# A change to a kernel

A Trainium2 kernel in raw Bass. Each change is traced through the code before it is run; then its result is given, and at the end why.

## The inputs

From the reference program:

~~~python
D_MODEL = 1024
BATCH = 1
SEQ = 256
DEPTH = 1
CHUNK = 64
CONV_WIDTH = 1024
CONV_K = 3
SSM_WIDTH = 512
SSM_GROUP = 16
SSM_GROUPS = SSM_WIDTH // SSM_GROUP
SSM_STATE = 64
DT_MIN = 1e-3
DT_MAX = 1e-1
N_BRANCHES = 2
IN_COLS = 3 * CONV_WIDTH + SSM_WIDTH + N_BRANCHES * D_MODEL
N_EXPERT_GROUPS = 4
EXPERTS_PER_GROUP = 8
N_EXPERTS = N_EXPERT_GROUPS * EXPERTS_PER_GROUP
EXPERT_FF = 512
TOP_K_INNER = 2
EPS = 1e-6
kernel_name = "hybrid_conv_s5_hiermoe_block"
_drawn_inputs = setup_inputs
def setup_inputs(seed: int = 0) -> dict:
    key = jax.random.key(seed)
    ks = jax.random.split(key, 24)
    f32 = jnp.float32
    nrm = lambda k, shape, scale: jax.random.normal(k, shape, f32) * scale
    L_, D = DEPTH, D_MODEL
    G, N, H = SSM_GROUPS, SSM_STATE, SSM_GROUP
    return {
        "x": nrm(ks[0], (BATCH, SEQ, D), 1.0),
        "norm_mix": 1.0 + nrm(ks[1], (L_, D), 0.01),
        "w_in": nrm(ks[2], (L_, D, IN_COLS), D ** -0.5),
        "conv_w": nrm(ks[3], (L_, CONV_K, 1, CONV_WIDTH), CONV_K ** -0.5),
        "conv_b": nrm(ks[4], (L_, CONV_WIDTH), 0.01),
        "w_conv_out": nrm(ks[5], (L_, CONV_WIDTH, D), CONV_WIDTH ** -0.5),
        "ssm_a_re": -0.5 + nrm(ks[6], (L_, G, N), 0.01),
        "ssm_a_im": jnp.pi * jnp.arange(N, dtype=f32)[None, None, :] + nrm(ks[7], (L_, G, N), 0.01),
        "ssm_log_dt": jax.random.uniform(ks[8], (L_, G), f32, math.log(DT_MIN), math.log(DT_MAX)),
        "ssm_b_re": nrm(ks[9], (L_, G, N, H), (2 * H) ** -0.5),
        "ssm_b_im": nrm(ks[10], (L_, G, N, H), (2 * H) ** -0.5),
        "ssm_c_re": nrm(ks[11], (L_, G, H, N), (2 * N) ** -0.5),
        "ssm_c_im": nrm(ks[12], (L_, G, H, N), (2 * N) ** -0.5),
        "ssm_d": nrm(ks[13], (L_, SSM_WIDTH), 1.0),
        "w_glu_a": nrm(ks[14], (L_, SSM_WIDTH, D), SSM_WIDTH ** -0.5),
        "w_glu_b": nrm(ks[15], (L_, SSM_WIDTH, D), SSM_WIDTH ** -0.5),
        "gate_bias": nrm(ks[16], (L_, N_BRANCHES, D), 0.01),
        "w_o": nrm(ks[17], (L_, D, D), D ** -0.5),
        "norm_ffn": 1.0 + nrm(ks[18], (L_, D), 0.01),
        "w_route_group": nrm(ks[19], (L_, D, N_EXPERT_GROUPS), D ** -0.5),
        "b_route_group": nrm(ks[20], (L_, N_EXPERT_GROUPS), 0.01),
        "w_route_expert": nrm(ks[21], (L_, D, N_EXPERTS), D ** -0.5),
        "b_route_expert": nrm(ks[22], (L_, N_EXPERTS), 0.01),
        "w_gate": nrm(jax.random.fold_in(ks[23], 0), (L_, N_EXPERTS, D, EXPERT_FF), D ** -0.5),
        "w_up": nrm(jax.random.fold_in(ks[23], 1), (L_, N_EXPERTS, D, EXPERT_FF), D ** -0.5),
        "w_down": nrm(jax.random.fold_in(ks[23], 2), (L_, N_EXPERTS, EXPERT_FF, D), EXPERT_FF ** -0.5),
        "norm_final": 1.0 + nrm(jax.random.fold_in(ks[23], 3), (D,), 0.01),
    }
def setup_inputs(seed=0):
    import zlib
    import numpy as np
    out = dict(_drawn_inputs(seed))
    spreads = {}
    factors = {'conv_b': 3.541,
     'ssm_a_re': 64.0,
     'ssm_log_dt': 16.452,
     'ssm_b_re': 25.32,
     'ssm_b_im': 17.075,
     'ssm_c_im': 12.059,
     'gate_bias': 8.0,
     'norm_ffn': 2.712,
     'b_route_group': 3.612,
     'b_route_expert': 8.0,
     'norm_final': 34.49,
     'ssm_a_im': 4.196,
     'ssm_c_re': 8.0}
    for name, (base, spread) in spreads.items():
        noise = np.random.default_rng([zlib.crc32(name.encode()), seed]).standard_normal(out[name].shape)
        drawn = base * np.exp(spread * noise) if base else spread * noise
        out[name] = __import__('jax').numpy.asarray(drawn.astype(out[name].dtype))
    for name, factor in factors.items():
        out[name] = (out[name] * factor).astype(out[name].dtype)
    return out
~~~

## The kernel

This version passes the check below. Parts that the changes do not touch are left out, as marked.

~~~python
from contextlib import ExitStack
import concourse.bass as bass
from concourse import mybir
D = 1024
T = 256
P = 128
KD = D // P
TB = T // P
SSM = 512
YB = SSM // P
GROUPS, STATE, GH = 32, 64, 16
ST = GROUPS * STATE // P
NEG, EG, NE = 4, 8, 32
FF = 512
KF = FF // P
EPS = 1e-6
UNIT = 4096
RING = 8
MIX_UNITS = 17
SLOTS = 32
PACK = P // SLOTS
PACKS = NE // PACK
PACK_UNITS = 12
ROUND_UNITS = PACKS * PACK_UNITS
BODY_PACKS = 2
BODY_UNITS = BODY_PACKS * PACK_UNITS
BODIES = PACKS // BODY_PACKS
ROUNDS = T // SLOTS
UNSELECTED = 1.0e4
TWO_PI = 6.283185307179586
PI_HI, PI_MID = 6.28125, 0.0019350051879882812
PI_LO = TWO_PI - PI_HI - PI_MID
ROUNDER = 12582912.0
PI_CLAMP = 3.1415925
EULER = 2.718281828459045
MASKED = -1.0e30
R_GMIX, R_CONVW, R_CONVB, R_GATEB, R_SSMD, R_ARE, R_AIM, N_ROWS = 0, 8, 32, 40, 56, 60, 76, 92
EVEN_BANKS, ODD_BANKS = (0, 1, 4, 5), (2, 3, 6, 7)
N_MAIN = 48
S5_LAG = 2
def mixer_schedule():
    order, step = [], 0
    for g in range(N_MAIN):
        order.append(("main", g))
        if g >= 4 and g % 2 == 0 and step < ST + S5_LAG:
            order.append(("s5", step))
            step += 1
    while step < ST + S5_LAG:
        order.append(("s5", step))
        step += 1
    return order
def block_kernel(nc, x_in, norm_mix, w_in, conv_w, conv_b, w_conv_out, a_re, a_im, log_dt, b_re, b_im,
# ... lines 53 to 57 left out
    ALU = mybir.AluOpType
    ACT = mybir.ActivationFunctionType
    AX = mybir.AxisListType
    SCHEDULE = mixer_schedule()
    ctx = ExitStack()
    with ctx:
        def sb(name, shape, dt=f32):
            return ctx.enter_context(nc.sbuf_tensor(name, shape, dt))
        def sem(name):
            return ctx.enter_context(nc.semaphore(name))
        ring = sb("ring", [P, RING, UNIT])
        hT = sb("hT", [P, KD, T])
        rows = sb("rows", [N_ROWS, P])
        cols = sb("cols", [P, 128])
        logdt_row = sb("logdt_row", [1, GROUPS])
        ident = sb("ident", [P, P])
        ones = sb("ones", [P, P])
        s5c = sb("s5c", [P, 16, ST])
        dt_t = sb("dt_t", [P, ST])
        eul = sb("eul", [P, ST])
        par_i = sb("par_i", [P, 1], i32)
        par = sb("par", [P, 2])
        sprod = sb("sprod", [P, 2, 2, T])
        lowT = sb("lowT", [P, 2, ST, 16])
        highT = sb("highT", [P, 2, ST, 16])
        ptmp = sb("ptmp", [P, 2, ST, 8])
        xs = sb("xs", [P, 2, T])
        v_sb = sb("v_sb", [P, 2, T + 2])
        ct = sb("ct", [P, 2, T])
        gate = sb("gate", [P, 2, T])
        stat = sb("stat", [P, 12])
        halfneg = sb("halfneg", [P, 2])
        wr = sb("wr", [P, KD, NEG + NE])
        br = sb("br", [P, NEG + NE])
        rs = sb("rs", [P, 16, TB])
        iota = sb("iota", [P, NE])
        slot_no = sb("slot_no", [P, SLOTS])
        member = sb("member", [P, TB, NE], bf16)
        upper16 = sb("upper16", [P, P], bf16)
        ones16 = sb("ones16", [P, P], bf16)
        cnt_f = sb("cnt_f", [P, 1])
        most = sb("most", [P, 1], i32)
        def region(name, n):
            flat = sb(name, [P, n])
            def view(at, *shape):
                size = 1
                for d in shape:
                    size *= d
                assert at + size <= n
                names = "abcd"[:len(shape)]
                form = f"p ({' '.join(names)}) -> p {' '.join(names)}"
                return flat[:, at:at + size].rearrange(form, **dict(zip(names, shape)))
            return view
        x_region = region("x_region", TB * D)
        x_sb = x_region(0, TB, D)
        rtmp = x_region(0, 4, T)
        turned = x_region(4 * T, 2, 2, T)
        h2_region = region("h2_region", TB * D)
        zb = h2_region(0, 2, ST, 2 * GH)
        zc = h2_region(D, 2, YB, 2, STATE)
        s_sb = h2_region(0, 4, 2, T)
        h2 = h2_region(0, TB, KD, P)
        m_region = region("m_region", KD * T)
        xn = m_region(0, TB, D)
        mixed = m_region(0, KD, T)
        y_sb = m_region(0, D)
        actT = m_region(D, KF, P)
        z_region = region("z_region", KD * T)
        bld = z_region(0, 2, ST, GH)
        btmp = z_region(512, 4, ST, GH)
        cld = z_region(1536, 2, YB, STATE)
        z_sb = z_region(0, KD, T)
        xT = z_region(0, KD, P)
        silu = z_region(1024, FF)
        act_sb = z_region(1536, KF, P)
        u_region = region("u_region", D)
        uT = u_region(0, YB, T)
        g_ffn = u_region(0, D)
        y_region = region("y_region", D)
        yT = y_region(0, YB, T)
        g_fin = y_region(0, D)
        bt_region = region("bt_region", YB * 2 * P)
        BT = bt_region(0, YB, 2, P)
        rt = bt_region(0, TB, 12, NE)
        ct_region = region("ct_region", 2 * YB * P)
        CT = ct_region(0, 2, YB, P)
        sel = ct_region(0, TB, PACK, SLOTS)
        wsel = ct_region(256, TB, PACK, SLOTS)
        weight = ct_region(576, TB, NE)
        rank = ct_region(640, TB, NE)
        wselT = ct_region(704, TB, P)
        rot_region = region("rot_region", UNIT)
        rot = rot_region(0, 2, 2, 4, T)
        extra = rot_region(0, UNIT)
        bank = [ctx.enter_context(nc.psum_tensor(f"bank{i}", [P, 512], f32)) for i in range(8)]
        loaded = [sem(f"loaded{i}") for i in range(RING)]
        extra_in = sem("extra_in")
        units_used = sem("units_used")
        x_in_s = [sem(f"x_in{i}") for i in range(TB)]
        rows_in = sem("rows_in")
        b_in = sem("b_in")
        c_in = sem("c_in")
        route_in = sem("route_in")
        ffn_in = sem("ffn_in")
        fin_in = sem("fin_in")
        consts = sem("consts")
        pool_step = sem("pool_step")
        act_step = sem("act_step")
        dve_step = sem("dve_step")
        sumsq = sem("sumsq")
        meansq = sem("meansq")
        rstd = sem("rstd")
        xn_ready = sem("xn_ready")
        cols_psum = sem("cols_psum")
        cols_ready = sem("cols_ready")
# ... lines 173 to 194 left out
        q_used = sem("q_used")
# ... lines 196 to 198 left out
        xs_ready = sem("xs_ready")
        z_ready = sem("z_ready")
        ya_psum = sem("ya_psum")
# ... lines 202 to 225 left out
        wselT_psum = sem("wselT_psum")
        wselT_ready = sem("wselT_ready")
        xT_act = sem("xT_act")
        xT_dve = sem("xT_dve")
        up_psum = sem("up_psum")
        silu_ready = sem("silu_ready")
        act_ready = sem("act_ready")
        actT_psum = sem("actT_psum")
        actT_ready = sem("actT_ready")
        down_psum = sem("down_psum")
        y_act = sem("y_act")
        y_dve = sem("y_dve")
        slots_moved = sem("slots_moved")
        moe_psum = sem("moe_psum")
        fg_ready = sem("fg_ready")
        out_act = sem("out_act")
        out_dve = sem("out_dve")
        stored = sem("stored")
        SKIPPED = MIX_UNITS % RING
        def mix_slot(u):
            return ring[:, u % RING, :]
        def mix_loaded(eng, u):
            eng.wait_ge(loaded[u % RING], 16 * (u // RING + 1))
        def w8(u):
            return mix_slot(u).rearrange("p (k n) -> p k n", k=KD)
        def w4(u):
            return mix_slot(u).rearrange("p (k n) -> p k n", k=4)
        U_U, U_XBC, U_CO, U_GA, U_GB, U_GLUB, U_GLUA, U_WO = 0, 1, 7, 9, 11, 13, 14, 15
        def psum_half(i):
            return bank[i // 2][:, (i % 2) * T:(i % 2) * T + T]
        def scaled_half(b, h):
            half = slice(512 * h, 512 * h + 512)
            return (h2[:, b, :, 64 * h:64 * h + 64].rearrange("p k q -> p q k"),
                    x_sb[:, b, half].rearrange("p (q k) -> p q k", k=KD),
                    g_ffn[:, half].rearrange("p (q k) -> p q k", k=KD))
        block = ctx.enter_context(nc.Block())
        @block.sync
        def _(sp):
            def in_cols(c0):
                return w_in[0].rearrange("(k p) n -> p k n", p=P)[:, :, c0:c0 + 512]
            xbc = [in_cols(part * D + half * 512) for half in range(2) for part in range(3)]
            co = w_conv_out[0].rearrange("(k p) n -> p k n", p=P)
# ... lines 268 to 273 left out
            for r, n, src in ((R_GMIX, KD, norm_mix[0]), (R_CONVW, 3 * KD, conv_w[0].rearrange("a b c -> (a b c)")),
                              (R_CONVB, KD, conv_b[0]), (R_GATEB, 2 * KD, gate_bias[0].rearrange("a c -> (a c)")),
                              (R_SSMD, YB, ssm_d[0]), (R_ARE, ST, a_re[0].rearrange("g n -> (g n)")),
                              (R_AIM, ST, a_im[0].rearrange("g n -> (g n)"))):
                sp.dma_start(rows[r:r + n, :], src.rearrange("(r c) -> r c", c=P)).then_inc(rows_in, 16)
            sp.dma_start(logdt_row[:], log_dt[0:1, :]).then_inc(rows_in, 16)
            for u, src in enumerate(sources):
                if u == 1:
                    for i, part in enumerate((b_re, b_im)):
                        sp.dma_start(bld[:, i], part[0].rearrange("(t g) n h -> (g n) t h", g=2)).then_inc(b_in, 16)
                    for i, part in enumerate((c_re, c_im)):
                        sp.dma_start(cld[:, i], part[0].rearrange("(b g) h n -> (g h) b n", g=8)).then_inc(c_in, 16)
                if u == 5:
                    sp.dma_start(wr[:, :, 0:NEG], w_rg[0].rearrange("(p k) n -> p k n", p=P)).then_inc(route_in, 16)
                    sp.dma_start(wr[:, :, NEG:], w_re[0].rearrange("(p k) n -> p k n", p=P)).then_inc(route_in, 16)
                    sp.dma_start(br[:, 0:NEG], b_rg.to_broadcast([P, NEG])).then_inc(route_in, 16)
                    sp.dma_start(br[:, NEG:], b_re_.to_broadcast([P, NE])).then_inc(route_in, 16)
                if u >= RING:
                    sp.wait_ge(units_used, u - RING + 1)
                sp.dma_start(mix_slot(u).rearrange("p (k n) -> p k n", k=src.shape[1]), src).then_inc(loaded[u % RING], 16)
            gate_v = w_gate[0].rearrange("e (p k) n -> p e (k n)", p=P)
            up_v = w_up[0].rearrange("e (p k) n -> p e (k n)", p=P)
            down_v = w_down[0].rearrange("e (p c) n -> p e (c n)", p=P)
            def load_round(used_base):
                with sp.Fori(0, BODIES) as it:
                    for v in range(BODY_UNITS):
                        pk, w = v // PACK_UNITS, v % PACK_UNITS
                        slot = (MIX_UNITS + v) % RING
                        dst, landed = (extra, extra_in) if v == 0 else (ring[:, slot, :], loaded[slot])
                        first = it * (BODY_PACKS * PACK) + pk * PACK
                        sp.wait_ge(units_used, used_base + it * BODY_UNITS + (v + MIX_UNITS - RING + 1))
                        if w < 8:
                            view = gate_v if w % 2 == 0 else up_v
                            src = view[:, bass.ds(first, PACK), (w // 2) * 1024:(w // 2 + 1) * 1024]
                        else:
                            src = down_v[:, bass.ds(first, PACK), (w - 8) * D:(w - 7) * D]
                        sp.dma_start(dst.rearrange("p (e n) -> p e n", e=PACK), src).then_inc(landed, 16)
            sp.wait_ge(s_ready, ST)
            load_round(0)
            sp.wait_ge(most_ready, 1)
            most_r = sp.value_load(most[0:1, 0:1], min_val=0, max_val=T)
            with sp.Fori(1, ROUNDS) as rnd:
                with sp.If(most_r > rnd * SLOTS):
                    load_round(rnd * ROUND_UNITS)
            for b, done in ((1, out_dve), (0, out_act)):
                sp.wait_ge(done, 1)
                sp.dma_start(out[0, b * P:(b + 1) * P, :], x_sb[:, b, :]).then_inc(stored, 16)
            sp.wait_ge(stored, 16 * TB)
        @block.gpsimd
        def _(pool):
            steps = [0]
            def link(ins):
                steps[0] += 1
                ins.then_inc(pool_step, 1)
                pool.wait_ge(pool_step, steps[0])
            nc.gpsimd.memset(halfneg[:], -0.5)
            nc.gpsimd.memset(eul[:], EULER)
            nc.gpsimd.memset(ones[:], 1.0)
            nc.gpsimd.memset(ones16[:], 1.0)
            nc.gpsimd.memset(zb, 0.0)
            nc.gpsimd.memset(v_sb[:], 0.0)
            nc.gpsimd.memset(lowT[:, 1], 0.0)
            nc.gpsimd.memset(highT[:, 1], 0.0)
            nc.gpsimd.memset(lowT[:, 0], 1.0)
            nc.gpsimd.memset(highT[:, 0], 1.0)
            link(nc.gpsimd.memset(ident[:], 0.0))
            nc.gpsimd.affine_select(out=ident[:], in_=ident[:], compare_op=ALU.not_equal, fill=1.0, base=0,
                                    pattern=[[-1, P]], channel_multiplier=1).then_inc(consts, 1)
            nc.gpsimd.affine_select(out=upper16[:], in_=ones[:], compare_op=ALU.is_gt, fill=0.0, base=0,
                                    pattern=[[1, P]], channel_multiplier=-1)
            nc.gpsimd.iota(iota[:], pattern=[[1, NE]], base=0, channel_multiplier=0,
                           allow_small_or_imprecise_dtypes=True)
            nc.gpsimd.iota(slot_no[:], pattern=[[1, SLOTS]], base=0, channel_multiplier=0,
                           allow_small_or_imprecise_dtypes=True).then_inc(slots_moved, 1)
            nc.gpsimd.iota(par_i[:], pattern=[[0, 1]], base=0, channel_multiplier=1).then_inc(consts, 1)
            pool.wait_ge(meansq, 1)
            nc.gpsimd.tensor_tensor(stat[:, 4:6], stat[:, 2:4], halfneg[:], ALU.pow).then_inc(rstd, 1)
            pool.wait_ge(cols_ready, 2)
            nc.gpsimd.tensor_tensor(dt_t[:], eul[:], s5c[:, 0, :], ALU.pow).then_inc(dt_ready, 1)
            pool.wait_ge(expo_ready, 1)
            nc.gpsimd.tensor_tensor(s5c[:, 2, :], eul[:], s5c[:, 1, :], ALU.pow).then_inc(rho_ready, 1)
            pool.wait_ge(powers_ready, 1)
            def rotations(b):
                if b >= 2:
                    pool.wait_ge(rot_used, b - 1)
                lo = [lowT[:, i, 4 * b:4 * b + 4, :].unsqueeze(2).to_broadcast([P, 4, 16, 16]) for i in range(2)]
                hi = [highT[:, i, 4 * b:4 * b + 4, :].unsqueeze(3).to_broadcast([P, 4, 16, 16]) for i in range(2)]
                o = [rot[:, b % 2, i].rearrange("p t (h l) -> p t h l", l=16) for i in range(2)]
                tmp = rtmp.rearrange("p t (h l) -> p t h l", l=16)
# ... lines 363 to 366 left out
                link(nc.gpsimd.tensor_tensor(tmp, lo[1], hi[0], ALU.mult))
                nc.gpsimd.tensor_tensor(o[1], o[1], tmp, ALU.add).then_inc(rot_ready, 1)
                pool.wait_ge(rot_ready, b + 1)
            def state_sums(t):
                s, sp = s_sb[:, t % 4], sprod[:, t % 2]
                pool.wait_ge(q_ready, t + 1)
                nc.gpsimd.tensor_tensor(s[:, 0, :], s[:, 0, :], sp[:, 1, :], ALU.subtract)
                nc.gpsimd.tensor_tensor(s[:, 1, :], s[:, 1, :], sp[:, 0, :], ALU.add).then_inc(s_ready, 1)
            rotations(0)
            rotations(1)
# ... lines 377 to 381 left out
            for b in range(TB):
                pool.wait_ge(x2_ready, 2 * b + 1)
                nc.gpsimd.tensor_tensor(*scaled_half(b, 0), ALU.mult).then_inc(xg_pool, 1)
            for n in range(2):
                pool.wait_ge(meansq, 2 + n)
                nc.gpsimd.tensor_tensor(stat[:, 4:6], stat[:, 2:4], halfneg[:], ALU.pow).then_inc(rstd, 1)
        @block.scalar
        def _(act):
            steps = [0]
            def link(ins):
                steps[0] += 1
                ins.then_inc(act_step, 1)
                act.wait_ge(act_step, steps[0])
# ... lines 395 to 422 left out
            def main(g):
                if g < 24:
                    j = g // 3
                    if g % 3 == 0:
                        act.wait_ge(xbc_psum, g + 1)
                        if j >= 2:
                            act.wait_ge(z_ready, j - 1)
                        nc.scalar.activation(xs[:, j % 2, :], bank[2 * (j % 2)][:, 0:T], ACT.Copy).then_inc(xs_ready, 1)
                elif g < 32:
                    n = g - 24
                    act.wait_ge(ya_psum, n + 1)
                    nc.scalar.activation(mixed[:, n, :], bank[n % 4][:, 0:T], ACT.Copy).then_inc(ya_ready, 1)
                elif g < 40:
# ... lines 436 to 446 left out
            def s5(t):
                if t >= 6 and (t - 6) % 4 == 0:
                    gelu((t - 6) // 4)
                if t == ST + S5_LAG - 1:
                    gelu(YB - 1)
            def gelu(b):
                act.wait_ge(ypre_ready, b + 1)
                nc.scalar.activation(yT[:, b, :], yT[:, b, :], ACT.Gelu_apprx_tanh).then_inc(y_ready, 1)
            for what, n in SCHEDULE:
                main(n) if what == "main" else s5(n)
            act.wait_ge(s_ready, ST)
            act.wait_ge(rot_ready, YB)
            for b in range(TB):
                act.dma_start(x_sb[:, b, :], x_in[0, b * P:(b + 1) * P, :]).then_inc(x_in_s[b], 16)
            act.dma_start(g_ffn, norm_ffn.to_broadcast([P, D])).then_inc(ffn_in, 16)
            act.wait_ge(ga_used, KD)
            for n in range(KD):
                act.wait_ge(glu_psum, 2 * n + 1)
                if n >= 2:
                    act.wait_ge(mixed_ready, n - 1)
                nc.scalar.activation(gate[:, n % 2, :], bank[2 * (n % 2)][:, 0:T], ACT.Sigmoid).then_inc(glu_sig, 1)
            act.wait_ge(glu_psum, 2 * KD)
            act.dma_start(g_fin, norm_final.unsqueeze(0).to_broadcast([P, D])).then_inc(fin_in, 16)
# ... lines 470 to 487 left out
            def experts(rnd):
                with act.Fori(0, BODIES) as it:
                    for pk in range(BODY_PACKS):
                        done = rnd * PACKS + it * BODY_PACKS + (pk + 1)
                        act.wait_ge(gather_psum, done * 2 - 1)
                        nc.scalar.activation(xT[:, 0:4, :], bank[6][:].rearrange("p (k s) -> p k s", k=4),
                                             ACT.Copy).then_inc(xT_act, 1)
                        act.wait_ge(wselT_psum, done)
                        nc.scalar.activation(wselT, bank[5][:, 0:TB * P].rearrange("p (b t) -> p b t", b=TB),
                                             ACT.Copy).then_inc(wselT_ready, 1)
                        act.wait_ge(up_psum, done)
                        nc.scalar.activation(silu, bank[4][:], ACT.Silu).then_inc(silu_ready, 1)
                        act.wait_ge(actT_psum, done)
                        nc.scalar.activation(actT, bank[4][:].rearrange("p (c s) -> p c s", c=KF),
                                             ACT.Copy).then_inc(actT_ready, 1)
                        act.wait_ge(down_psum, done)
                        nc.scalar.activation(y_sb[:, 0:512], bank[6][:], ACT.Copy).then_inc(y_act, 1)
            experts(0)
# ... lines 506 to 522 left out
        def _(dve):
            steps = [0]
            def link(ins):
                steps[0] += 1
                ins.then_inc(dve_step, 1)
                dve.wait_ge(dve_step, steps[0])
            V = nc.vector
            def mean_square():
                V.tensor_scalar(stat[:, 2:4], stat[:, 0:2], 1.0 / D, EPS, ALU.mult, ALU.add).then_inc(meansq, 1)
# ... lines 532 to 534 left out
            for b in range(TB):
                V.tensor_scalar(xn[:, b, :], x_sb[:, b, :], stat[:, 4 + b:5 + b], None, ALU.mult).then_inc(xn_ready, 1)
            dve.wait_ge(cols_ready, 2)
            dve.wait_ge(dt_ready, 1)
            are, aim = cols[:, R_ARE:R_ARE + ST], cols[:, R_AIM:R_AIM + ST]
            def c(i):
                return s5c[:, i, :]
# ... lines 542 to 592 left out
            def power(i, k, tbl):
                return tbl[:, i, :, k:k + 1]
# ... lines 595 to 629 left out
            def conv(j):
                s = j % 2
                w = [cols[:, R_CONVW + KD * i + j:R_CONVW + KD * i + j + 1] for i in range(3)]
                dve.wait_ge(xs_ready, j + 1)
                dve.wait_ge(xbc_psum, 3 * j + 3)
                link(V.tensor_tensor(v_sb[:, s, 2:T + 2], bank[2 * s + 1][:, T:2 * T], xs[:, s, :], ALU.mult))
                link(V.tensor_scalar(ct[:, 0, :], v_sb[:, s, 2:T + 2], w[2], cols[:, R_CONVB + j:R_CONVB + j + 1],
                                     ALU.mult, ALU.add))
                link(V.scalar_tensor_tensor(ct[:, 1, :], v_sb[:, s, 1:T + 1], w[1], ct[:, 0, :], ALU.mult, ALU.add))
                link(V.scalar_tensor_tensor(ct[:, 0, :], v_sb[:, s, 0:T], w[0], ct[:, 1, :], ALU.mult, ALU.add))
                V.tensor_tensor(z_sb[:, j, :], bank[2 * s + 1][:, 0:T], ct[:, 0, :], ALU.mult).then_inc(z_ready, 1)
                dve.wait_ge(z_ready, j + 1)
            def s5_step(t):
                b, q = t // 4, t % 4
# ... lines 644 to 660 left out
                if t >= 4:
                    dve.wait_ge(q_used, t - t % 2 - 2)
                V.tensor_tensor(s_sb[:, t % 4], zst, cos2, ALU.mult)
                ins = V.tensor_tensor(sprod[:, t % 2], zst, sin2, ALU.mult)
# ... lines 665 to 669 left out
            def y_pre(b):
                dve.wait_ge(q_used, 4 * b + 4)
                V.scalar_tensor_tensor(yT[:, b, :], uT[:, b, :], cols[:, R_SSMD + b:R_SSMD + b + 1],
                                       bank[6 + b % 2][:, 0:T], ALU.mult, ALU.add).then_inc(ypre_ready, 1)
            def main(g):
                if g < 24 and g % 3 == 2:
                    conv(g // 3)
                elif 32 <= g < 40:
                    n = g - 32
                    dve.wait_ge(ga_ready, n + 1)
                    V.tensor_tensor(mixed[:, n, :], mixed[:, n, :], gate[:, n % 2, :], ALU.mult).then_inc(ga_used, 1)
            def s5(t):
                if t < ST:
                    s5_step(t)
                if t >= 6 and (t - 6) % 4 == 0:
                    y_pre((t - 6) // 4)
                if t == ST + S5_LAG - 1:
                    y_pre(YB - 1)
# ... lines 688 to 691 left out
            for n in range(KD):
# ... lines 693 to 695 left out
                link(V.tensor_tensor(xs[:, 1, :], xs[:, 0, :], z_sb[:, n, :], ALU.mult))
                V.tensor_tensor(mixed[:, n, :], mixed[:, n, :], xs[:, 1, :], ALU.add).then_inc(mixed_ready, 1)
                dve.wait_ge(mixed_ready, n + 1)
            dve.wait_ge(ffn_in, 16)
# ... lines 700 to 712 left out
            def per_token(ap, n):
                return ap.unsqueeze(2).to_broadcast([P, TB, n])
            def over_tokens(ap, n):
                return ap.unsqueeze(1).to_broadcast([P, TB, n])
            def rcol(i, n=NE):
                return rt[:, :, i, 0:n]
            def first_match(hot, values, best, n, tmp):
                link(V.tensor_tensor(tmp, values, per_token(best, n), ALU.is_equal))
                link(V.scalar_tensor_tensor(tmp, tmp, -64.0, over_tokens(iota[:, 0:n], n), ALU.mult, ALU.add))
                link(V.tensor_reduce(rs[:, 15, :], tmp, AX.X, ALU.min))
                link(V.tensor_tensor(hot, tmp, per_token(rs[:, 15, :], n), ALU.is_equal))
# ... lines 724 to 762 left out
            def experts(rnd):
                with dve.Fori(0, BODIES) as it:
                    for pk in range(BODY_PACKS):
# ... lines 766 to 769 left out
                        V.tensor_tensor(sel, slot_no[:].unsqueeze(1).unsqueeze(1).to_broadcast(shape),
                                        rank[:, :, bass.ds(first, PACK)].unsqueeze(3).to_broadcast(shape),
                                        ALU.is_equal).then_inc(sel_ready, 1)
                        dve.wait_ge(sel_ready, done)
                        V.tensor_tensor(wsel, sel,
                                        weight[:, :, bass.ds(first, PACK)].unsqueeze(3).to_broadcast(shape),
                                        ALU.mult).then_inc(wsel_ready, 1)
                        dve.wait_ge(gather_psum, done * 2)
                        V.tensor_copy(xT[:, 4:8, :], bank[7][:].rearrange("p (k s) -> p k s", k=4)).then_inc(xT_dve, 1)
                        dve.wait_ge(silu_ready, done)
                        dve.wait_ge(up_psum, done)
                        V.tensor_tensor(act_sb.rearrange("p c q -> p q c"),
                                        silu.rearrange("p (q c) -> p q c", c=KF),
                                        bank[5][:].rearrange("p (q c) -> p q c", c=KF), ALU.mult).then_inc(act_ready, 1)
                        dve.wait_ge(down_psum, done)
                        V.tensor_copy(y_sb[:, 512:D], bank[7][:]).then_inc(y_dve, 1)
                V.tensor_scalar(slot_no[:], slot_no[:], float(SLOTS), None, ALU.add).then_inc(slots_moved, 1)
            experts(0)
            dve.wait_ge(most_ready, 1)
# ... lines 789 to 800 left out
            link(V.tensor_tensor(stat[:, 0:2], stat[:, 6:10:2], stat[:, 7:11:2], ALU.add))
            mean_square()
            dve.wait_ge(rstd, 3)
            V.tensor_scalar(x_sb[:, 1, :], x_sb[:, 1, :], stat[:, 5:6], None, ALU.mult).then_inc(out_dve, 1)
        @block.tensor
        def _(pe):
            MM = nc.tensor.matmul
            pe.wait_ge(consts, 1)
            pe.wait_ge(rows_in, 16 * 8)
            nc.tensor.transpose(bank[0][:, 0:N_ROWS], rows[:], ident[0:N_ROWS, 0:N_ROWS])
            MM(bank[0][:, 128:128 + GROUPS], ones[0:1, :], logdt_row[:], start=True, stop=True).then_inc(cols_psum, 1)
            for b in range(TB):
                pe.wait_ge(xn_ready, b + 1)
                for k in range(KD):
                    ins = nc.tensor.transpose(psum_half(8 + k)[:, b * P:(b + 1) * P], xn[:, b, k * P:(k + 1) * P], ident[:])
                    if b == TB - 1:
                        ins.then_inc(hT_psum, 1)
            owed = [0]
            def project(dst, w, n, rhs, done, kn=KD):
                for k in range(kn):
                    ins = MM(dst, w[:, k, n * P:(n + 1) * P], rhs[:, k, :], start=k == 0, stop=k == kn - 1)
                    if k == 0 and owed[0]:
                        ins.then_inc(units_used, owed[0])
                        owed[0] = 0
                return ins.then_inc(done, 1)
            mix_loaded(pe, U_U)
            for i, k in enumerate(EVEN_BANKS + ODD_BANKS):
                pe.wait_ge(*((hT_act, i + 1) if i < 4 else (hT_dve, i - 3)))
                ins = MM(psum_half(4), w8(U_U)[:, k, 0:P], hT[:, k, :], start=i == 0, stop=i == KD - 1)
            ins.then_inc(u_psum, 1)
            for n in range(1, YB):
                project(psum_half(4 + n), w8(U_U), n, hT, u_psum)
            owed[0] += 1
            pe.wait_ge(zb_ready, 1)
            for i in range(2):
                for b in range(YB):
                    ins = nc.tensor.transpose(bank[4 + i][:, b * P:(b + 1) * P],
                                              zb[:, i, 4 * b:4 * b + 4, :].rearrange("p t h -> p (t h)"), ident[:])
            ins.then_inc(bt_psum, 1)
            pe.wait_ge(zc_ready, 1)
            for i in range(2):
                for b in range(YB):
                    ins = nc.tensor.transpose(bank[6 + i][:, b * P:(b + 1) * P],
                                              zc[:, i, b].rearrange("p g n -> p (g n)"), ident[:])
            ins.then_inc(bt_psum, 1)
            def main(g):
                if g < 24:
                    j, part = g // 3, g % 3
                    unit = U_XBC + 3 * (j // 4) + part
                    if g == 0:
                        pe.wait_ge(cols_ready, 2)
                    if g == 3:
                        pe.wait_ge(u_ready, YB)
                    if part == 0 and j >= 2:
                        pe.wait_ge(z_ready, j - 1)
                    mix_loaded(pe, unit)
                    s = 2 * (j % 2)
                    dst = (bank[s][:, 0:T], bank[s + 1][:, 0:T], bank[s + 1][:, T:2 * T])[part]
                    project(dst, w8(unit), j % 4, hT, xbc_psum)
                elif g < 32:
                    n = g - 24
                    if n == 0:
                        pe.wait_ge(z_ready, KD)
                    if n >= 4:
                        pe.wait_ge(ya_ready, n - 3)
                    mix_loaded(pe, U_CO + n // 4)
                    project(bank[n % 4][:, 0:T], w8(U_CO + n // 4), n % 4, z_sb, ya_psum)
                elif g < 40:
                    n = g - 32
                    pe.wait_ge(*((ya_ready, n + 5) if n < 4 else (ga_ready, n - 3)))
                    mix_loaded(pe, U_GA + n // 4)
                    project(bank[n % 4][:, 0:T], w8(U_GA + n // 4), n % 4, hT, ga_psum)
                else:
                    n = g - 40
                    pe.wait_ge(*((ga_ready, n + 5) if n < 4 else (gb_ready, n - 3)))
                    mix_loaded(pe, U_GB + n // 4)
                    project(bank[n % 4][:, 0:T], w8(U_GB + n // 4), n % 4, hT, gb_psum)
                if g in (11, 23):
                    owed[0] += 3
                if g >= 24 and g % 4 == 3:
                    owed[0] += 1
            def s5(t):
                if t < ST and t % 2 == 0:
                    b, q = t // 4, t % 4
                    if t == 0:
                        pe.wait_ge(bt_ready, 1)
                        pe.wait_ge(u_ready, YB)
                    if t >= 2:
                        pe.wait_ge(bu_used, t)
                    for i in range(2):
                        for n in range(2):
                            r = slice(32 * (q + n), 32 * (q + n) + 32)
                            ins = MM(bank[4 + n][:, i * T:(i + 1) * T], BT[r, b, i, :], uT[r, b, :],
                                     start=True, stop=True)
                    ins.then_inc(bu_psum, 2)
                if t > S5_LAG and t % 2:
# ... lines 897 to 903 left out
                    for i in range(2):
                        for n in range(2):
                            c = slice(32 * (q + n), 32 * (q + n) + 32)
                            ins = MM(bank[6 + b % 2][c, 0:T], CT[:, i, b, c], s_sb[:, (t + n) % 4, i, :],
                                     start=i == 0, stop=i == 1)
                    ins.then_inc(q_used, 2)
            for what, n in SCHEDULE:
                main(n) if what == "main" else s5(n)
            def project_out(k):
                pe.wait_ge(mixed_ready, k + 1)
                mix_loaded(pe, U_WO + k // 4)
                for b in range(TB):
                    for h in range(2):
                        ins = MM(bank[4 + 2 * b + h][:], mixed[:, k, b * P:(b + 1) * P],
                                 w4(U_WO + k // 4)[:, k % 4, 512 * h:512 * h + 512], start=k == 0, stop=k == KD - 1)
                        if k == KD - 1:
                            ins.then_inc(wo_psum, 1)
            pe.wait_ge(y_ready, YB)
            pe.wait_ge(gb_ready, KD)
            for n in range(KD):
# ... lines 924 to 950 left out
            for b in range(TB):
                n = NEG + NE
                for k in range(KD):
                    ins = MM(bank[4][:, b * n:(b + 1) * n], hT[:, k, b * P:(b + 1) * P], wr[:, k, :],
                             start=k == 0, stop=k == KD - 1)
            ins.then_inc(logits_psum, 1)
            pe.wait_ge(member_ready, 1)
            MM(bank[5][:, 0:NE], upper16[:], member[:, 0, :], start=True, stop=True)
            MM(bank[5][:, NE:2 * NE], ones16[:], member[:, 0, :], start=True, stop=False)
            MM(bank[5][:, NE:2 * NE], upper16[:], member[:, 1, :], start=False, stop=True)
            MM(bank[5][:, 2 * NE:3 * NE], ones16[:], member[:, 0, :], start=True, stop=False)
            MM(bank[5][:, 2 * NE:3 * NE], ones16[:], member[:, 1, :], start=False, stop=True).then_inc(rank_psum, 1)
            def experts(rnd):
                with pe.Fori(0, BODIES) as it:
                    for pk in range(BODY_PACKS):
                        expert_pack(rnd, it, pk)
            def expert_pack(rnd, it, pk):
                done = rnd * PACKS + it * BODY_PACKS + (pk + 1)
                def unit(w):
                    v = pk * PACK_UNITS + w
                    u = MIX_UNITS + v
                    bodies = rnd * BODIES + it
                    if v == 0:
                        pe.wait_ge(extra_in, (bodies + 1) * 16)
                        return extra.rearrange("p (e n) -> p e n", e=PACK)
                    slot = u % RING
                    per_body = BODY_UNITS // RING - (slot == SKIPPED)
                    fills = bodies * per_body + (u // RING + 1 - (slot == SKIPPED))
                    pe.wait_ge(loaded[slot], fills * 16)
                    return ring[:, slot, :].rearrange("p (e n) -> p e n", e=PACK)
                pe.wait_ge(sel_ready, done)
                if pk == 0:
                    pe.wait_ge(h2_ready, TB)
                for k in range(KD):
                    for b in range(TB):
                        ins = MM(bank[6 + k // 4][:, (k % 4) * P:(k % 4 + 1) * P], h2[:, b, k, :],
                                 sel[:, b].rearrange("p e s -> p (e s)"), start=b == 0, stop=b == TB - 1)
                    if k % 4 == 3:
                        ins.then_inc(gather_psum, 1)
                pe.wait_ge(wsel_ready, done)
                for b in range(TB):
                    ins = nc.tensor.transpose(bank[5][:, b * P:(b + 1) * P],
                                              wsel[:, b].rearrange("p e s -> p (e s)"), ident[:])
                ins.then_inc(wselT_psum, 1)
                pe.wait_ge(xT_act, done)
                for w in range(8):
                    if w == 1:
                        pe.wait_ge(wselT_ready, done)
                    if w == 4:
                        pe.wait_ge(xT_dve, done)
                    wt = unit(w)
                    for kk in range(2):
                        k = 2 * (w // 2) + kk
                        for e in range(PACK):
                            q = slice(SLOTS * e, SLOTS * e + SLOTS)
                            ins = MM(bank[4 + w % 2][q, :], xT[:, k, q], wt[:, e, 512 * kk:512 * kk + 512],
# ... lines 1007 to 1009 left out
                    else:
                        ins.then_inc(up_psum, 1)
                pe.wait_ge(up_psum, done)
                pe.sem_inc(units_used, 1)
                pe.wait_ge(act_ready, done)
                for c in range(KF):
                    ins = nc.tensor.transpose(bank[4][:, c * P:(c + 1) * P], act_sb[:, c, :], ident[:])
                ins.then_inc(actT_psum, 1)
                pe.wait_ge(actT_ready, done)
                for c in range(KF):
                    wt = unit(8 + c)
# ... lines 1021 to 1027 left out
                    else:
                        ins.then_inc(down_psum, 1)
                pe.wait_ge(down_psum, done)
                pe.sem_inc(units_used, 1)
                pe.wait_ge(y_act, done)
                pe.wait_ge(y_dve, done)
                for b in range(TB):
                    for h in range(2):
# ... lines 1036 to 1044 left out
_INS = ["x", "norm_mix", "w_in", "conv_w", "conv_b", "w_conv_out", "ssm_a_re", "ssm_a_im", "ssm_log_dt",
# ... lines 1046 to 1048 left out
def kernel(**inputs):
# ... lines 1050 to 1054 left out
    for name in _INS:
        a = np.ascontiguousarray(inputs[name])
        arrays[f"in_{name}"] = a
        args.append(nc.dram_tensor(f"in_{name}", a.shape, mybir.dt.from_np(a.dtype), kind="ExternalInput").ap())
    args.append(nc.dram_tensor("out_dram", (1, T, D), mybir.dt.float32, kind="ExternalOutput").ap())
# ... lines 1060 to 1063 left out
~~~

## The check

Each version is built for the chip and then run in the instruction-level simulator with its race detector on. The run must end, and the outputs must be finite and agree with the reference within bounds. A version can fail by a data race, a semaphore race, a deadlock, NaN or inf, wrong values, a read of memory that it has not written, or a refusal by the build. The simulator fills memory that was never written with NaN and refuses most reads of bytes that still belong to an earlier tile. The race detector takes semaphore waits and drains, with what follows from them, as order. Queue order serves between TensorE's matmuls and transposes, except in the row-tile case below; on another engine it does not order a compute instruction's write after an earlier compute instruction's read, whatever the distance. It also counts as data races, when nothing orders them, two engines on one PSUM bank and 32-partition quadrant, reads included; two matmuls from different row tiles of one tiling mode into one bank and quadrant; and two Pool instructions in which different Q7 cores both read or both write the same 16 partitions, the cores being counted from each operand's start partition. A wait on an engine's compute instruction covers its earlier compute instructions. Most reads of SBUF or PSUM bytes last written under another tensor's name are refused, padding included.

## Change 1, to the kernel above

~~~diff
--- before.py
+++ after.py
@@ -77,14 +77,7 @@
         eul = sb("eul", [P, ST])
         par_i = sb("par_i", [P, 1], i32)
         par = sb("par", [P, 2])
-        sprod = sb("sprod", [P, 2, 2, T])
-        lowT = sb("lowT", [P, 2, ST, 16])
-        highT = sb("highT", [P, 2, ST, 16])
         ptmp = sb("ptmp", [P, 2, ST, 8])
-        xs = sb("xs", [P, 2, T])
-        v_sb = sb("v_sb", [P, 2, T + 2])
-        ct = sb("ct", [P, 2, T])
-        gate = sb("gate", [P, 2, T])
         stat = sb("stat", [P, 12])
         halfneg = sb("halfneg", [P, 2])
         wr = sb("wr", [P, KD, NEG + NE])
@@ -136,22 +129,30 @@
         y_region = region("y_region", D)
         yT = y_region(0, YB, T)
         g_fin = y_region(0, D)
-        bt_region = region("bt_region", YB * 2 * P)
-        BT = bt_region(0, YB, 2, P)
-        rt = bt_region(0, TB, 12, NE)
-        ct_region = region("ct_region", 2 * YB * P)
-        CT = ct_region(0, 2, YB, P)
-        sel = ct_region(0, TB, PACK, SLOTS)
-        wsel = ct_region(256, TB, PACK, SLOTS)
-        weight = ct_region(576, TB, NE)
-        rank = ct_region(640, TB, NE)
-        wselT = ct_region(704, TB, P)
+        conv_region = region("conv_region", 8 * T + 8)
+        xs = conv_region(0, 2, T)
+        v_sb = conv_region(2 * T, 2, T + 2)
+        ct = conv_region(4 * T + 4, 2, T)
+        gate = conv_region(6 * T + 4, 2, T)
+        rt = conv_region(0, TB, 12, NE)
+        sel = conv_region(768, TB, PACK, SLOTS)
+        wsel = conv_region(1024, TB, PACK, SLOTS)
+        wselT = conv_region(1280, TB, P)
+        weight = conv_region(1536, TB, NE)
+        rank = conv_region(1600, TB, NE)
+        s5_region = region("s5_region", UNIT)
+        BT = s5_region(0, YB, 2, P)
+        CT = s5_region(1024, 2, YB, P)
+        sprod = s5_region(2048, 2, 2, T)
+        lowT = s5_region(3072, 2, ST, 16)
+        highT = s5_region(3584, 2, ST, 16)
+        extra1 = s5_region(0, UNIT)
         rot_region = region("rot_region", UNIT)
         rot = rot_region(0, 2, 2, 4, T)
-        extra = rot_region(0, UNIT)
+        extra0 = rot_region(0, UNIT)
         bank = [ctx.enter_context(nc.psum_tensor(f"bank{i}", [P, 512], f32)) for i in range(8)]
         loaded = [sem(f"loaded{i}") for i in range(RING)]
-        extra_in = sem("extra_in")
+        extra_in = [sem(f"extra_in{i}") for i in range(2)]
         units_used = sem("units_used")
         x_in_s = [sem(f"x_in{i}") for i in range(TB)]
         rows_in = sem("rows_in")
@@ -241,7 +242,8 @@
         out_act = sem("out_act")
         out_dve = sem("out_dve")
         stored = sem("stored")
-        SKIPPED = MIX_UNITS % RING
+        extra = (extra0, extra1)
+        SKIPPED = [(MIX_UNITS + v) % RING for v in range(len(extra))]
         def mix_slot(u):
             return ring[:, u % RING, :]
         def mix_loaded(eng, u):
@@ -299,7 +301,7 @@
                     for v in range(BODY_UNITS):
                         pk, w = v // PACK_UNITS, v % PACK_UNITS
                         slot = (MIX_UNITS + v) % RING
-                        dst, landed = (extra, extra_in) if v == 0 else (ring[:, slot, :], loaded[slot])
+                        dst, landed = (extra[v], extra_in[v]) if v < len(extra) else (ring[:, slot, :], loaded[slot])
                         first = it * (BODY_PACKS * PACK) + pk * PACK
                         sp.wait_ge(units_used, used_base + it * BODY_UNITS + (v + MIX_UNITS - RING + 1))
                         if w < 8:
@@ -309,6 +311,7 @@
                             src = down_v[:, bass.ds(first, PACK), (w - 8) * D:(w - 7) * D]
                         sp.dma_start(dst.rearrange("p (e n) -> p e n", e=PACK), src).then_inc(landed, 16)
             sp.wait_ge(s_ready, ST)
+            sp.wait_ge(q_used, ST)
             load_round(0)
             sp.wait_ge(most_ready, 1)
             most_r = sp.value_load(most[0:1, 0:1], min_val=0, max_val=T)
@@ -331,7 +334,7 @@
             nc.gpsimd.memset(ones[:], 1.0)
             nc.gpsimd.memset(ones16[:], 1.0)
             nc.gpsimd.memset(zb, 0.0)
-            nc.gpsimd.memset(v_sb[:], 0.0)
+            nc.gpsimd.memset(v_sb, 0.0)
             nc.gpsimd.memset(lowT[:, 1], 0.0)
             nc.gpsimd.memset(highT[:, 1], 0.0)
             nc.gpsimd.memset(lowT[:, 0], 1.0)
@@ -816,8 +819,10 @@
                     if b == TB - 1:
                         ins.then_inc(hT_psum, 1)
             owed = [0]
-            def project(dst, w, n, rhs, done, kn=KD):
+            def project(dst, w, n, rhs, done, kn=KD, arrives=None):
                 for k in range(kn):
+                    if arrives is not None:
+                        pe.wait_ge(arrives, k + 1)
                     ins = MM(dst, w[:, k, n * P:(n + 1) * P], rhs[:, k, :], start=k == 0, stop=k == kn - 1)
                     if k == 0 and owed[0]:
                         ins.then_inc(units_used, owed[0])
@@ -859,12 +864,12 @@
                     project(dst, w8(unit), j % 4, hT, xbc_psum)
                 elif g < 32:
                     n = g - 24
-                    if n == 0:
-                        pe.wait_ge(z_ready, KD)
+                    if n <= 1:
+                        pe.wait_ge(z_ready, KD - 1 + n)
                     if n >= 4:
                         pe.wait_ge(ya_ready, n - 3)
                     mix_loaded(pe, U_CO + n // 4)
-                    project(bank[n % 4][:, 0:T], w8(U_CO + n // 4), n % 4, z_sb, ya_psum)
+                    project(bank[n % 4][:, 0:T], w8(U_CO + n // 4), n % 4, z_sb, ya_psum, arrives=z_ready if n == 0 else None)
                 elif g < 40:
                     n = g - 32
                     pe.wait_ge(*((ya_ready, n + 5) if n < 4 else (ga_ready, n - 3)))
@@ -970,12 +975,12 @@
                     v = pk * PACK_UNITS + w
                     u = MIX_UNITS + v
                     bodies = rnd * BODIES + it
-                    if v == 0:
-                        pe.wait_ge(extra_in, (bodies + 1) * 16)
-                        return extra.rearrange("p (e n) -> p e n", e=PACK)
+                    if v < len(extra):
+                        pe.wait_ge(extra_in[v], (bodies + 1) * 16)
+                        return extra[v].rearrange("p (e n) -> p e n", e=PACK)
                     slot = u % RING
-                    per_body = BODY_UNITS // RING - (slot == SKIPPED)
-                    fills = bodies * per_body + (u // RING + 1 - (slot == SKIPPED))
+                    per_body = BODY_UNITS // RING - (slot in SKIPPED)
+                    fills = bodies * per_body + (u // RING + 1 - (slot in SKIPPED))
                     pe.wait_ge(loaded[slot], fills * 16)
                     return ring[:, slot, :].rearrange("p (e n) -> p e n", e=PACK)
                 pe.wait_ge(sel_ready, done)
~~~

### Trace

1. The diff in order.
- `sprod`, `lowT`, `highT`, `xs`, `v_sb`, `ct`, `gate` stop being separate tensors.
- `conv_region` (2056 words) takes `xs`, `v_sb`, `ct`, `gate`, then `rt`, `sel`, `wsel`, `wselT`, `weight`, `rank`.
- `s5_region` (4096 words) takes `BT`, `CT`, `sprod`, `lowT`, `highT`, then `extra1`. `extra` becomes `extra0`.
- `extra_in` becomes two semaphores; `extra` a tuple; `SKIPPED` a list.
- `load_round` sends v = 0 and 1 to the extras.
- SP gains `sp.wait_ge(q_used, ST)`.
- `memset(v_sb, 0.0)` drops the `[:]`.
- `project` gains `arrives`; main g = 24 waits `z_ready` 7 and then per k; g = 25 waits 8.
- `unit` uses the two extras and the list.

2. Bounds of the views. `conv_region`: `xs` 0–512, `v_sb` 512–1028, `ct` 1028–1540, `gate` 1540–2052, within 2056. Later set: `rt` 2*12*32 = 768, so 0–768; `sel` 768–1024; `wsel` 1024–1280; `wselT` 1280–1536; `weight` 1536–1600; `rank` 1600–1664. No two of either set overlap. `s5_region`: `BT` 0–1024, `CT` 1024–2048, `sprod` 2048–3072, `lowT` 3072–3584, `highT` 3584–4096; `extra1` covers all of it. Each set is disjoint, and the assert in `view` holds.

3. Space. Removed words: sprod 1024, tables 1024, xs 512, v_sb 516, ct 512, gate 512, bt 1024, ct_region 1024 = 6148. Added: 2056 + 4096 = 6152, so 16 bytes more. In bytes per partition: ring 131072, hT 8192, the small tensors together 6748, which makes 146012; regions x, h2, m, z 32768; u, y 8192; conv 8224; s5 16384; rot 16384. The total is 227964 against 229376 (224 KiB). The Trainium skill gives about 208 KiB usable after a scratch carveout, yet the earlier total of 227948 is stated to pass, so that carveout is not charged in full here. Rounded to 32 bytes, the old `v_sb` took 2080 and the new conv region is exactly 8224, so the rounded growth is zero. It fits.

4. Operand forms. The views are access patterns of the same kind as `zb`, which is already passed bare to `memset`. Printed uses such as `v_sb[:, s, 2:T + 2]`, `lowT[:, 1]` and `tbl[:, i, :, k:k + 1]` index them normally. All start at partition 0 and every offset is a whole fp32. The zero columns of `v_sb` are still written by Pool before `consts`, under the one name `conv_region`, so padding and later reads agree in name.

5. Does the first write of `rt` overtake a read of `xs` or `v_sb`? The last printed user is the GLU loop on the Vector engine: `link(V.tensor_tensor(xs[:, 1, :], xs[:, 0, :], ...))`, then an add with `then_inc(mixed_ready, 1)` and `dve.wait_ge(mixed_ready, n + 1)`. At n = 7 the wait of 8 closes every earlier Vector read. `rt`, `sel`, `wsel`, `weight` and `rank` come later in that same stream. Scalar's conv writes of `xs` were observed through `xs_ready`, and its sigmoid writes of `gate` precede the `mixed` results. The GLU waits at 693–695 are left out, but they are untouched.

6. `wselT` is written by Scalar over old `ct`. It waits `wselT_psum`, raised by TensorE transposes that wait `wsel_ready`, a Vector instruction long after the last `ct` read. Across packs `wselT` keeps its own offsets, so its recurrence is as before the move.

7. May the DMA into `extra1` overwrite live S5 data? Before `load_round(0)`, SP waits `s_ready` 16 and `q_used` 16. `q_used` rises by 2 at t = 3, 5, ..., 17: eight times, 16 in all, equal to ST = 32*64/128. So the threshold means the last CT matmul, t = 17, has completed. The last BT matmul is at t = 14, earlier on TensorE, and is covered. The engine copies that wrote BT and CT precede those reads; the exact CT wait is left out.

8. `sprod`: Vector writes it, Pool's `state_sums` reads it and raises `s_ready`; 16 covers all of those. `lowT` and `highT`: Vector builds them, Pool waits `powers_ready`, and `rotations` reads them with `pool.wait_ge(rot_ready, b + 1)` at the end. The call order at 377–381 is left out, but states 12–15 need rotation 3, so `state_sums(15)` follows it through the rotation consumer. `s_ready` therefore orders the table reads too.

9. Can the new SP wait deadlock? All 17 mixer units are issued before it, the last needing `units_used` 9. In SCHEDULE s5 step 0 falls after g = 4 and step 17 after g = 38. TensorE reaches step 17 using mixer units already issued, and none of the expert units. No cycle forms.

10. Counts in the ring. MIX_UNITS = 17, so v = 0 maps to slot 1 and v = 1 to slot 2: SKIPPED = [1, 2]. Slot 2 held mixer units 2 and 10, two fills. v = 9: u = 26, fills 26//8 + 1 - 1 = 3; v = 17: u = 34, fills 4. Per body 24//8 - 1 = 2, matching v = 9 and 17. Slot 1: v = 8 gives 3, v = 16 gives 4, also right. Slot 3 is untouched: v = 2, u = 19, fills 3 after mixer units 3 and 11.

11. Reuse. For v = 1 in body `it`, SP waits 24*it + 11 uses; the prior `extra1` use was number 24*(it-1) + 19 = 24*it - 5, already included. For v = 9 in body 0 the wait is 19, above the 11 uses that free slot 2. Last body, it = 3: `extra_in[1]` must be 64 in round 0, four DMAs of 16. Rounds advance `bodies` by 4 consecutively. Each extra has its own semaphore, and its next DMA waits on consumption, so increments never mix.

12. The conv-out change. At g = 24 the destination is bank 0 columns 0–256. `z_ready` 7 means conv(6) is done with banks 0 and 1, and Scalar's read of bank 0 for j = 6 precedes conv(6) through `xs_ready`. Meanwhile conv(7) uses banks 2 and 3, so there is no bank conflict.

13. Data for those matmuls: k = 0 waits 1, k = 6 waits 7, k = 7 waits 8, and conv(j) raises the count after writing `z_sb[:, j]`. Thus `z_sb[:, 7]` is never read early; the concurrent Vector write is to a different column block. g = 25 waits 8 again. The k = 0 matmul still increments `units_used` by 3; TensorE completes matmuls in program order, as the Trainium skill states, so xbc units 4–6 have been read by then.

14. Weighing: the riskiest access is the `extra1` DMA over `CT` and the power tables; `sp.wait_ge(q_used, ST)` with the preceding `s_ready` wait closes it. The early bank 0 matmul is closed by `z_ready` 7 plus per-k waits. Remaining doubt is an unprinted scratch use of a moved buffer. The forecast is a pass.

Verdict before the run: it passes the check (chance of passing: 88 in 100).

### Result

The version passed the check.

## Why change 1 passed

A near version failed with a data race:

~~~text
PsumBankConflict: PSUM bank conflict (core 0): PE WRITE(bank0) and the earlier Activation READ(bank0) both use PSUM bank 0, partitions 0-31, and nothing orders them: the earlier instruction is Activation instruction #27 and engine PE is only synchronized with Activation instructions through #25.
Prior Instruction I-593 : ACT Activation wait:S[z_ready]>=5 out=[dt.float32@conv_region_set:[[2056, 128], [1, 256]]] in=[dt.float32@bank0_set:[[512, 128], [1, 256]], 0, 1, 0] func=ActivationFunctionType.Copy  update:S[xs_ready]++1
[cut]
~~~

From that version to this one:

~~~diff
--- before.py
+++ after.py
@@ -865,6 +865,6 @@
                 elif g < 32:
                     n = g - 24
-                    if n == 1:
-                        pe.wait_ge(z_ready, KD)
+                    if n <= 1:
+                        pe.wait_ge(z_ready, KD - 1 + n)
                     if n >= 4:
                         pe.wait_ge(ya_ready, n - 3)
~~~

The place where the near version breaks is the conv-out projection at g = 24. Its `arrives=z_ready` waits begin at a count of 1 for k = 0. Those per-k waits protect only the `z_sb` operand, while the destination `bank[n % 4][:, 0:T]` is bank 0, which Scalar still reads for conv block j = 6 through `bank[2 * (j % 2)]`.

`pe.wait_ge(z_ready, KD - 1 + n)` is 7 at n = 0. `conv(6)` raises the seventh count and itself waits `xs_ready` 7, so Scalar's copy of block 6 has finished before the first matmul writes bank 0.

The near version had only `if n == 1:`. Its message shows Activation #27 with `z_ready` >= 5, which is j - 1 for j = 6, reading bank 0 unordered with a TensorE write. Before that first matmul, TensorE's highest `z_ready` wait was 6, at g = 21, which covers blocks up to j = 5 only.

The rule that two engines on one bank and quadrant must be ordered is stated by the check and the message. The Trainium skill's PSUM page also calls such an overlap a hardware error. Block 7 uses banks 2 and 3, so a count of 7 suffices.

The trace in hindsight. The forecast was right. Step 12 decided it: it took `z_ready` 7 back through `xs_ready` to Scalar's read of bank 0, the ordering whose absence the near run reports. Step 13 added the operand side, with waits of 1 to 8 for k = 0 to 7. 

Recounted: `q_used` rises eight times by 2 to 16, v = 9 and v = 17 need fills 3 and 4, and space totals 227964 bytes.

Steps 5, 7 and 8 leaned on left-out lines: the GLU waits, the CT wait before the transposed weights are used, and the order of `rotations` and `state_sums` calls. The pass settles those doubts for the simulator; nothing here was run on a chip.

To carry over. When one early wait is split into per-operand waits, check what else that wait ordered, in particular another engine's last read of the PSUM bank the first matmul writes.
